# A change to a kernel

A Trainium2 kernel in raw Bass. Each change is traced through the code before it is run; then its result is given, and at the end why.

## The inputs

From the reference program:

~~~python
D_MODEL = 1024
BATCH = 1
SEQ = 256
DEPTH = 2
DEC_BATCH = 8
DEC_SEQ = 8
PAST_LEN = 2048
PAGE_SIZE = 128
MIX_WIDTH = D_MODEL
A_WIDTH = MIX_WIDTH // 2
B_WIDTH = MIX_WIDTH - A_WIDTH
CHUNK_A = 128
A_HEADS = 4
A_HEAD_DIM = A_WIDTH // A_HEADS
B_EXPAND = 128
B_HEADS = B_WIDTH // B_EXPAND
B_DK = B_EXPAND
B_DV = B_WIDTH // B_HEADS
B_QK = B_HEADS * B_DK
CHUNK_B = 64
IN_COLS = 2 * A_WIDTH + 2 * B_QK + 2 * B_WIDTH
SPLITS = [A_WIDTH, 2 * A_WIDTH, 2 * A_WIDTH + B_QK, 2 * A_WIDTH + 2 * B_QK, 2 * A_WIDTH + 2 * B_QK + B_WIDTH]
D_FF = 2816
N_EXPERTS = 8
TOP_K = 2
N_DENSE = (DEPTH + 1) // 2
N_MOE = DEPTH // 2
ALPHA = (2.0 * DEPTH) ** 0.25
BETA = (8.0 * DEPTH) ** -0.25
LN_EPS = 1e-5
RMS_EPS = 1e-6
kernel_name = "hymba_gmlp_hgrn2_deepnorm_adaln_moe_step"
_drawn_inputs = setup_inputs
def setup_inputs(seed: int = 0) -> dict:
    key = jax.random.key(seed)
    ks = jax.random.split(key, 32)
    def nrm(k, shape, scale):
        return jax.random.normal(k, shape, jnp.float32) * scale
    d = D_MODEL
    gate_offset = jnp.concatenate([jnp.zeros((2 * d,), jnp.float32), jnp.ones((d,), jnp.float32),
                                   jnp.zeros((2 * d,), jnp.float32), jnp.ones((d,), jnp.float32)])
    return {
        'x_prompt': nrm(ks[0], (BATCH, SEQ, d), 1.0),
        'x_sample': nrm(ks[1], (DEC_BATCH, DEC_SEQ, d), 1.0),
        'state_hgrn': nrm(ks[2], (DEPTH, DEC_BATCH, B_HEADS, B_DK, B_DV), 0.5),
        'c_prompt': nrm(ks[3], (BATCH, d), 1.0),
        'c_sample': nrm(ks[4], (DEC_BATCH, d), 1.0),
        'w_ada': nrm(ks[5], (DEPTH, d, 6 * d), 0.2 * d ** -0.5),
        'b_ada': nrm(ks[6], (DEPTH, 6 * d), 0.02) + gate_offset,
        'w_in': nrm(ks[7], (DEPTH, d, IN_COLS), d ** -0.5),
        'w_out': nrm(ks[8], (DEPTH, MIX_WIDTH, d), BETA * MIX_WIDTH ** -0.5),
        'a_ln_w': 1.0 + nrm(ks[9], (DEPTH, A_WIDTH), 0.02),
        'a_ln_b': nrm(ks[10], (DEPTH, A_WIDTH), 0.02),
        'a_ws': nrm(ks[11], (DEPTH, A_HEADS, CHUNK_A, CHUNK_A), CHUNK_A ** -0.5),
        'a_bs': 1.0 + nrm(ks[12], (DEPTH, A_HEADS, CHUNK_A), 0.02),
        'lb_logits': nrm(ks[13], (DEPTH, B_QK), 0.5),
        'b_norm_w': 1.0 + nrm(ks[14], (DEPTH, B_DV), 0.02),
        'ln1_w': 1.0 + nrm(ks[15], (DEPTH, d), 0.02),
        'ln1_b': nrm(ks[16], (DEPTH, d), 0.02),
        'ln2_w': 1.0 + nrm(ks[17], (DEPTH, d), 0.02),
        'ln2_b': nrm(ks[18], (DEPTH, d), 0.02),
        'w_ff_gate': nrm(ks[19], (N_DENSE, d, D_FF), d ** -0.5),
        'w_ff_up': nrm(ks[20], (N_DENSE, d, D_FF), d ** -0.5),
        'w_ff_down': nrm(ks[21], (N_DENSE, D_FF, d), BETA * D_FF ** -0.5),
        'w_router': nrm(ks[22], (N_MOE, d, N_EXPERTS), d ** -0.5),
        'e_gate': nrm(ks[23], (N_MOE, N_EXPERTS, d, D_FF), d ** -0.5),
        'e_up': nrm(ks[24], (N_MOE, N_EXPERTS, d, D_FF), d ** -0.5),
        'e_down': nrm(ks[25], (N_MOE, N_EXPERTS, D_FF, d), BETA * D_FF ** -0.5),
    }
def setup_inputs(seed=0):
    import zlib
    import numpy as np
    out = dict(_drawn_inputs(seed))
    spreads = {}
    factors = {'a_ln_w': 8.018, 'a_ln_b': 8.204, 'a_bs': 4.836, 'b_norm_w': 6.038}
    for name, (base, spread) in spreads.items():
        noise = np.random.default_rng([zlib.crc32(name.encode()), seed]).standard_normal(out[name].shape)
        drawn = base * np.exp(spread * noise) if base else spread * noise
        out[name] = __import__('jax').numpy.asarray(drawn.astype(out[name].dtype))
    for name, factor in factors.items():
        out[name] = (out[name] * factor).astype(out[name].dtype)
    return out
~~~

## The kernel

This version passes the check below. Parts that the changes do not touch are left out, as marked.

~~~python
from contextlib import ExitStack
import concourse.bass as bass
from concourse import mybir
ALU = mybir.AluOpType
ACT = mybir.ActivationFunctionType
AX = mybir.AxisListType
F32 = mybir.dt.float32
F32R = mybir.dt.float32r
I32 = mybir.dt.int32
P = 128
class Signal:
    def __init__(self, sem, per=1, base=0):
        self.sem, self.per, self.base = sem, per, base
    def at(self, turn, i=0):
        return turn * self.per + (self.base + i + 1)
def hybrid_trunk(nc, x_prompt, x_sample, state_hgrn, c_prompt, c_sample, w_ada, b_ada, w_in, w_out,
# ... lines 17 to 19 left out
    D = x_prompt.shape[2]
    TP = x_prompt.shape[1]
    NB, DS = x_sample.shape[0], x_sample.shape[1]
    TS = NB * DS
    T = TP + TS
    DEPTH = w_ada.shape[0]
    KD = D // P
# ... lines 27 to 33 left out
    NC = 1 + NB
    TILES = [(0, P), (P, P), (TP, TS)]
    NT = len(TILES)
    CW = 256
    SLOT = KD * CW
    NFC = DFF // CW
    LEVELS = [64, 32, 16, 8, 4, 2, 1]
    NL = len(LEVELS) + 1
    assert TP == 2 * P and D == NFC * 0 + KD * P and DEPTH == 2 and DFF % CW == 0 and DS == 8
    WIN_ORDER = [6, 7, 4, 5, 8, 9, 2, 3, 0, 1, 10, 11]
    ADA_A = 2 * KD * P // CW
    NADA = 6 * D // CW
    NWIN = len(WIN_ORDER)
# ... lines 47 to 55 left out
    MOE_ORDER = []
# ... lines 57 to 75 left out
    NALL = DEPTH * NADA
# ... lines 77 to 83 left out
    group_ada, n = {}, ADA_A
    for key, cnt_ in GROUPS.items():
        group_ada[key] = list(range(n, n + cnt_))
# ... lines 87 to 108 left out
    with ExitStack() as ctx:
        def sb(name, shape, dt=F32, c=ctx):
            return c.enter_context(nc.sbuf_tensor(name, shape, dt))
        def signal(name, per=1, base=0):
            return Signal(ctx.enter_context(nc.semaphore(name)), per, base)
        raw = sb("raw_ring", [P, RAW, SLOT])
        w_hi = sb("w_hi", [P, SPL, SLOT], F32R)
        w_lo = sb("w_lo", [P, SPL, SLOT], F32R)
# ... lines 117 to 123 stand in the diff
        in_seq = sb("in_seq", [TS, NB])
        in_half = sb("in_half", [TS, NB // 2])
# ... lines 126 to 132 stand in the diff
        lnA = sb("lnA", [P, DEPTH, 4 * KD])
# ... lines 134 to 140 stand in the diff
        mixer = ExitStack()
        act_hi = sb("act_hi", [P, KD, T], F32R, c=mixer)
        act_lo = sb("act_lo", [P, KD, T], F32R, c=mixer)
        lvl_mask = sb("lvl_mask", [P, NL - 1, P], c=mixer)
# ... lines 145 to 154 left out
            S = sb("S", [P, H, T], c=c1)
# ... lines 156 to 175 left out
        with ExitStack() as c2:
# ... lines 177 to 179 left out
            with ExitStack() as cx:
                sb("lnx_pad", [P, (NT * NE * P - 4 * T)], c=cx)
                lnx = sb("lnx", [P, 4, T], c=cx)
# ... lines 183 to 185 left out
            sil2 = sb("sil", [P, 2, 512], c=c2)
            aa2 = sb("aa", [P, 2, 512], c=c2)
            sil, aa = (a[:].rearrange("p c n -> p (c n)")[:, 0:2 * T] for a in (sil2, aa2))
            lg = sb("lg", [P, 8, NT, NE], c=c2)
            cmp = sb("cmp", [P, 2, NT, NE, NE], c=c2)
# ... lines 191 to 196 stand in the diff
            with ExitStack() as c4:
                hf = sb("hf", [P, KD, T], c=c4)
# ... lines 199 to 214 left out
        bank = [ctx.enter_context(nc.psum_tensor(f"bank{i}", [P, 512], F32)) for i in range(8)]
# ... lines 216 to 219 left out
        consts = signal("consts")
# ... lines 221 to 226 left out
        hi_ready = signal("hi_ready")
        lo_ready = signal("lo_ready")
# ... lines 229 to 234 stand in the diff
        pool_link = signal("pool_link")
# ... lines 236 to 288 left out
        dev_ready = signal("dev_ready", 2 * KD)
        sq_ready = signal("sq_ready", 2 * KD)
# ... lines 291 to 296 stand in the diff
        xn_ready = signal("xn_ready", 8)
# ... lines 298 to 314 left out
        sel_ready = signal("sel_ready")
# ... lines 316 to 343 left out
        def tiled(ap):
# ... lines 345 to 351 stand in the diff
                return tiled(w_out[l])[:, :, c * CW:(c + 1) * CW]
            if kind == "gate":
                return tiled(w_ff_gate[0])[:, :, c * CW:(c + 1) * CW]
            if kind == "up":
                return tiled(w_ff_up[0])[:, :, c * CW:(c + 1) * CW]
            return tiled(w_ff_down[0])[:, 2 * c:2 * c + 2, :]
# ... lines 358 to 364 stand in the diff
                return tiled(e_down[0, e])[:, c0 // P + 2 * i:c0 // P + 2 * i + 2, :]
            k0, nk = i * KD // parts[b], KD // parts[b]
            return tiled((e_gate if kind == "gate" else e_up)[0, e])[:, k0:k0 + nk, c0:c0 + w]
        def expert_slot(buf, s, kind, b):
            n = D if kind == "down" else EB[b][1]
# ... lines 370 to 377 left out
        def _(sp):
# ... lines 379 to 386 left out
            sp.dma_start(crow[1:NC, :], c_sample).then_inc(crow_in.sem, 16)
# ... lines 388 to 396 left out
            sp.dma_start(w_rt[:], tiled(w_router[0])).then_inc(rows_in.sem, 16)
            for n in range(4, len(loads)):
                load(*loads[n])
            def expert_load(i, before_it):
                e, kind, b, part = MOE_ORDER[i]
                s = moe_raw(i)
                sp.wait_ge(lo_ready.sem, before_it)
                sp.dma_start(expert_slot(raw, s, kind, b), expert_source(e, kind, b, part)).then_inc(raw_in[s].sem, 16)
# ... lines 405 to 413 left out
            for n, (half, t) in enumerate((half, t) for half in range(2) for t in range(NT)):
# ... lines 415 to 418 left out
                sp.wait_ge(out_read[half].sem, t + 1)
# ... lines 420 to 423 left out
        def _(pool):
            count = [0]
            def link(ins):
                count[0] += 1
                ins.then_inc(pool_link.sem, 1)
                pool.wait_ge(pool_link.sem, count[0])
# ... lines 430 to 447 stand in the diff
                nb = P // (2 * h)
                one = ones[:, 0:P // 2].rearrange("p (b j) -> p b j", j=h)
                link(pool.affine_select(out=right, in_=one, compare_op=ALU.is_ge, fill=0.0, base=0,
                                        pattern=[[-2 * h, nb], [0, h]], channel_multiplier=1))
                link(pool.affine_select(out=right, in_=right, compare_op=ALU.is_ge, fill=0.0, base=h - 1,
                                        pattern=[[2 * h, nb], [0, h]], channel_multiplier=-1))
# ... lines 454 to 460 left out
            link(pool.affine_select(out=in_seq[:], in_=ones[0:TS, 0:NB], compare_op=ALU.is_ge, fill=0.0, base=0,
                                    pattern=[[-DS, NB]], channel_multiplier=1))
            link(pool.affine_select(out=in_seq[:], in_=in_seq[:], compare_op=ALU.is_ge, fill=0.0, base=DS - 1,
                                    pattern=[[DS, NB]], channel_multiplier=-1))
            link(pool.tensor_tensor(in_half[:], in_seq[:, 0:NB // 2], in_seq[:, NB // 2:NB], ALU.add))
            link(pool.affine_select(out=same_seq[:].rearrange("p (b s) -> p b s", s=DS),
                                    in_=in_seq[:].unsqueeze(2).to_broadcast([TS, NB, DS]), compare_op=ALU.is_ge,
                                    fill=0.0, base=0, pattern=[[DS, NB], [1, DS]], channel_multiplier=-1))
            link(pool.affine_select(out=lower_e[:], in_=ones[:, 0:NE * NE].rearrange("p (i j) -> p i j", j=NE),
                                    compare_op=ALU.is_ge, fill=0.0, base=-1, pattern=[[1, NE], [-1, NE]],
# ... lines 471 to 476 stand in the diff
                else:
# ... lines 478 to 487 left out
                pool.memset(S[:], 0.0).then_inc(consts.sem, 1)
                pool.wait_ge(ws_read.sem, ws_read.at(l, 0))
                pool.affine_select(out=wsT[:], in_=wsT[:], compare_op=ALU.is_ge, fill=0.0, base=0,
                                   pattern=[[0, H], [1, P]], channel_multiplier=-1).then_inc(ws_masked.sem, 1)
                if l == 0:
                    pool.wait_ge(ada_used.sem, NALL)
# ... lines 494 to 498 left out
                pool.wait_ge(lvl_done.sem, lvl_done.at(l, NL - 2))
# ... lines 500 to 503 left out
                pool.dma_start(st_prompt[l, 0].rearrange("h d v -> d h v"), stp).then_inc(sp_out.sem, 16)
# ... lines 505 to 516 stand in the diff
            return raw_slot(s)
        def chunk_end(key):
            kind, l, c = key
            if kind == "win":
# ... lines 521 to 523 left out
            if kind == "wout":
                return wo_mm.sem, wo_mm.at(l, 2 * c + 1)
            if kind == "gate":
                return g_mm.sem, g_mm.at(c, 1)
# ... lines 528 to 536 stand in the diff
        TOP_K = 2
        H2 = [(half, t) for half in range(2) for t in range(NT)]
# ... lines 539 to 544 left out
        def _(pe):
# ... lines 546 to 551 left out
                pe.matmul(out, wh, xl, start=False, stop=False)
                return pe.matmul(out, wl, xh, start=False, stop=stop)
# ... lines 554 to 583 stand in the diff
                for i in group_ada.get((w, m), []) if l == 0 else []:
                    ada(i)
# ... lines 586 to 607 left out
            def win(l, w):
                wh, wl = split_chunk(("win", l, WIN_ORDER[w]))
                tok = WIN_ORDER[w] // 2 in (1, 4)
                for m in range(NT if tok else 2):
                    pe.wait_ge(proj_read.sem, n_proj[0] - 1)
                    b = proj_bank(n_proj[0])
                    for kk in range(KD):
# ... lines 615 to 618 left out
                        else:
                            cols = slice(m * P, (m + 1) * P)
                            last = split_mm(b[:, 0:T], act_hi[:, kk, :], act_lo[:, kk, :],
                                            wh[:, kk, cols], wl[:, kk, cols], kk == 0, kk == KD - 1)
# ... lines 623 to 628 stand in the diff
                if i:
                    pe.wait_ge(P_read.sem, P_read.at(l, i - 1))
                a, b = (Z, Z) if i < NL - 1 else (k, q)
                small = i == NL - 1 or LEVELS[i] < DS
# ... lines 633 to 637 left out
            def shift(l, i):
                pe.wait_ge(z_ready.sem, z_ready.at(l, KD * i))
                pe.matmul(sum_banks(i)[0][:, 0:T], ones[:], xT[:, 0, :], start=True, stop=True).then_inc(sh_mm.sem, 1)
            def sums(l, i, m):
# ... lines 642 to 644 left out
                pe.wait_ge(dev_ready.sem, dev_ready.at(l, KD * i + m))
                last = pe.matmul(a[:, 0:T], ones[:], xT[:, m, :], start=(m == 0), stop=(m == KD - 1))
                if m == KD - 1:
                    last.then_inc(sum_mm.sem, 1)
                pe.wait_ge(sq_ready.sem, sq_ready.at(l, KD * i + m))
                pe.matmul(b[:, 0:T], ones[:], lnx[:, m % 2, :], start=(m == 0), stop=(m == KD - 1)).then_inc(sq_used.sem, 1)
# ... lines 651 to 661 left out
            pe.wait_ge(consts.sem, 1)
# ... lines 663 to 678 left out
            for l in range(DEPTH):
                for w in range(NWIN):
# ... lines 681 to 689 left out
                    if w == 4:
                        pe.wait_ge(ws_masked.sem, l + 1)
                        for h in range(H):
                            last = pe.matmul(bank[7][0:TS, h * TS:(h + 1) * TS], rep8[:],
                                             wsT[0:DS, h, 0:DS].unsqueeze(1).to_broadcast([DS, NB, DS]),
                                             start=True, stop=True)
                        last.then_inc(ws_T.sem, 1)
# ... lines 697 to 704 stand in the diff
                    if t == 2:
                        pe.wait_ge(proj_read.sem, proj_read.at(l, NEV - 1))
                    b = bank[(6, 7, 1)[t]]
                    bias = bsr[:] if t < 2 else bsr[:, :, 0:DS].unsqueeze(2).to_broadcast([1, H, NB, DS])
                    pe.matmul(b[:, 0:H * n], ones[0:1, :], bias, start=True, stop=False)
# ... lines 710 to 843 left out
            def turn_tokens(i):
                half, t = H2[i]
# ... lines 846 to 862 left out
            for t in range(NT):
                for r0, r1, t0 in rows_of[t]:
                    last = pe.matmul(bank[5][r0:r1, 384 + t * NE:384 + (t + 1) * NE], lgT[:, t0:t0 + r1 - r0], ident[0:NE, 0:NE],
                                     start=True, stop=True)
            last.then_inc(rt_T.sem, 1)
            def places():
                pe.wait_ge(sel_ready.sem, 1)
                for t, t0, n in VTILES:
                    for u in range(t):
                        pe.matmul(bank[6][:, t * NE:(t + 1) * NE], ones[:], sel[:, u, :], start=(u == 0), stop=False)
                    for r0, r1, _ in rows_of[t]:
                        pe.matmul(bank[6][r0:r1, t * NE:(t + 1) * NE], before[0:n, 0:r1 - r0], sel[0:n, t, :],
                                  start=(t == 0), stop=True)
                for t, t0, n in VTILES:
                    last = pe.matmul(bank[6][:, NT * NE:(NT + 1) * NE], ones[0:n, :], sel[0:n, t, :],
# ... lines 878 to 883 left out
            def fill(rd, p, f):
# ... lines 885 to 1035 left out
            for half in range(2):
                pe.wait_ge(y_ready.sem, 2 * half + 2)
# ... lines 1038 to 1043 left out
        def _(act):
            links = [0]
            def link(ins):
                links[0] += 1
                ins.then_inc(act_link.sem, 1)
                act.wait_ge(act_link.sem, links[0])
            done = [0]
            def make_hi(upto):
                while done[0] <= min(upto, NSPLIT - 1):
                    i = done[0]
                    slot = loaded(act, ("w", i))
                    if i >= SPL:
                        act.wait_ge(*chunk_end(split_keys[i - SPL]))
# ... lines 1057 to 1066 stand in the diff
                    act.activation(lnx[:, 2, :], sum_banks(i)[0][:, 0:T], ACT.Copy, scale=1.0 / P).then_inc(sh_ready.sem, 1)
                    act.activation(warm[:], eps[:, 0:1], ACT.Sqrt)
                act.wait_ge(dev_ready.sem, dev_ready.at(l, KD * i + m))
                if m >= 2:
                    act.wait_ge(sq_used.sem, sq_used.at(l, KD * i + m - 2))
                act.activation(lnx[:, m % 2, :], xT[:, m, :], ACT.Square).then_inc(sq_ready.sem, 1)
            def deviation(l, i):
                act.wait_ge(sum_mm.sem, sum_mm.at(l, i))
                a = sum_banks(i)[0][:, 0:T]
                act.activation(lnx[:, 3, :], a, ACT.Copy, scale=1.0 / D).then_inc(md_ready.sem, 1)
                act.activation(lnx[:, 2, :], a, ACT.Square, scale=1.0 / D).then_inc(msq_ready.sem, 1)
                act.wait_ge(var_ready.sem, var_ready.at(l, i))
                act.activation(nmean[:], nmean[:], ACT.Sqrt, bias=eps[:, 0:1]).then_inc(sd_ready.sem, 1)
            def tokens_high(i):
                half, t = H2[i]
                act.wait_ge(h2_T.sem, i + 1)
                act.activation(tok_hi[:, t, 512 * half:512 * half + 512], bank[1 + i % 4][:, :], ACT.Copy).then_inc(h2_hi.sem, 1)
            def modulated(l, i, out):
                sh, sc = 3 * KD * i, 3 * KD * i + KD
                for a in range(4):
                    if (l, i) == (0, 0):
                        act.wait_ge(mod_read.sem, mod_read.at(0, 0))
# ... lines 1089 to 1099 left out
                    if (l, i) != (DEPTH - 1, 1):
                        ks = slice(2 * a, 2 * a + 2)
                        act.wait_ge(hp_ready.sem, hp_ready.at(l, 4 * i + a))
                        act.wait_ge(hs_ready.sem, hs_ready.at(l, 4 * i + a))
                        act.activation(act_hi[:, ks, :], out[:, ks, :], ACT.Copy).then_inc(h_hi.sem, 1)
                    elif a >= 2:
                        tokens_high(a - 2)
            def expert_hi(rd, first, upto):
                for i in range(first, min(upto, NR - 1) + 1):
# ... lines 1109 to 1112 left out
                    act.activation(w_hi[:, (NSPLIT + i) % SPL, :], raw[:, s, :], ACT.Copy).then_inc(hi_ready.sem, 1)
# ... lines 1114 to 1123 left out
            for l in range(DEPTH):
                modulated(l, 0, hmix)
                base = split_index[("win", l, WIN_ORDER[0])]
                for w in range(NWIN):
                    make_hi(min(base + w + 2, base + NWIN - 1))
                    what, half = WIN_ORDER[w] // 2, WIN_ORDER[w] % 2
# ... lines 1130 to 1150 left out
                    if w == 2:
                        act.wait_ge(ws_T.sem, ws_T.at(l, 0))
                        act.activation(wsT[:].rearrange("p h t -> p (h t)"), bank[7][:, :], ACT.Copy).then_inc(ws_read.sem, 1)
# ... lines 1154 to 1167 left out
                act.wait_ge(D_ready.sem, D_ready.at(l, NL - 1))
                act.activation(D_[:], D_[:], ACT.Exp).then_inc(E_ready.sem, 1)
                for t, t0, n in VTILES:
                    act.wait_ge(kd_T.sem, kd_T.at(l, t))
                    act.activation(kd[0:n, t, :], bank[3 + t][0:n, :], ACT.Copy).then_inc(kd_ready.sem, 1)
                act.wait_ge(sp_mm.sem, sp_mm.at(l, 0))
                act.activation(kdsp[:, NT * AW:SLOT], bank[6][:, :], ACT.Copy).then_inc(sp_ready.sem, 1)
                act.wait_ge(mx_read.sem, mx_read.at(l, 2))
                act.activation(act_hi[:, 0:H, :], ug[:, 0:H, :], ACT.Copy).then_inc(mix_hi.sem, 1)
                base = split_index[("wout", l, 0)]
# ... lines 1178 to 1186 left out
                def mixed(t):
                    _, t0, n = VTILES[t]
                    act.wait_ge(ob_ready.sem, ob_ready.at(l, t))
                    act.activation(act_hi[:, H:2 * H, t0:t0 + n], ug[:, H:2 * H, t0:t0 + n], ACT.Copy).then_inc(mix_hi.sem, 1)
# ... lines 1191 to 1235 left out
            act.activation(lgT[:], bank[5][0:NE, 0:T], ACT.Copy).then_inc(rt_row.sem, 1)
            tokens_high(2)
            act.activation(spread[:, 0:2, 0:P], ident[:].unsqueeze(1).to_broadcast([P, 2, P]), ACT.Copy)
            act.activation(spread[0:TS, 2, P - TS:P], ident[0:TS, 0:TS], ACT.Copy).then_inc(spread_ready.sem, 1)
# ... lines 1240 to 1250 left out
            def gathered(rd, p, f):
                act.wait_ge(gx_mm.sem, gx_mm.at(rd, NF * p + f))
                act.activation(xg_hi[p % 2][:, 2 * f:2 * f + 2, :].rearrange("p k s -> p (k s)"),
                               bank[gather_bank(p, f)][:, :], ACT.Copy).then_inc(xg_hi_ready.sem, 1)
# ... lines 1255 to 1263 left out
            def turned(rd, e, b):
# ... lines 1265 to 1269 left out
                act.activation(aT_hi[:].rearrange("p j s -> p (j s)")[:, 0:w], bank[7][:, 0:w], ACT.Copy).then_inc(ea_hi.sem, 1)
# ... lines 1271 to 1277 left out
            def experts(rd):
# ... lines 1279 to 1285 left out
                for e in range(NE):
# ... lines 1287 to 1299 left out
                    for b in range(1, NEB):
# ... lines 1301 to 1315 left out
                        if b == 2:
# ... lines 1317 to 1321 left out
                            act.activation(GT[:, TP:T], bank[0][:, 2 * MW + P - TS:2 * MW + P], ACT.Copy).then_inc(GT_read.sem, 1)
# ... lines 1323 to 1345 left out
            for t, t0, n in VTILES:
                act.wait_ge(out_T.sem, NT + t + 1)
                act.activation(xtok[0:n, t, D // 2:D], bank[(6, 7, 0)[t]][0:n, :], ACT.Copy).then_inc(out_read[1].sem, 1)
        @block.vector
        def _(dve):
            links = [0]
            def link(ins):
                links[0] += 1
                ins.then_inc(dve_link.sem, 1)
                dve.wait_ge(dve_link.sem, links[0])
            done = [0]
            def make_lo(upto):
                while done[0] <= min(upto, NSPLIT - 1):
                    i = done[0]
                    dve.wait_ge(hi_ready.sem, i + 1)
                    dve.tensor_tensor(w_lo[:, i % SPL, :], raw_slot(landed["w", i][0]),
                                      w_hi[:, i % SPL, :].bitcast(F32), ALU.subtract).then_inc(lo_ready.sem, 1)
                    done[0] += 1
            def expert_lo(rd, first, upto):
                for i in range(first, min(upto, NR - 1) + 1):
                    s, r = moe_raw(i), (NSPLIT + i) % SPL
                    dve.wait_ge(hi_ready.sem, rd * NR + (NSPLIT + i + 1))
                    dve.tensor_tensor(w_lo[:, r, :], raw[:, s, :], w_hi[:, r, :].bitcast(F32),
                                      ALU.subtract).then_inc(lo_ready.sem, 1)
# ... lines 1370 to 1373 left out
            def center(l, i, m):
# ... lines 1375 to 1377 left out
                dve.tensor_tensor(xT[:, m, :], xT[:, m, :], lnx[:, 2, :], ALU.subtract).then_inc(dev_ready.sem, 1)
            def quarter(row, a):
                return row.unsqueeze(1).to_broadcast([P, 2, T])
            def minus_mean(l, i, a):
                ks = slice(2 * a, 2 * a + 2)
                link(dve.tensor_tensor(xT[:, ks, :], xT[:, ks, :], quarter(lnx[:, 3, :], a), ALU.subtract))
            def deviation(l, i):
                dve.wait_ge(dev_ready.sem, dev_ready.at(l, KD * i + KD - 1))
                dve.wait_ge(msq_ready.sem, msq_ready.at(l, i))
                dve.wait_ge(sq_used.sem, sq_used.at(l, KD * i + KD - 1))
                dve.scalar_tensor_tensor(nmean[:], sum_banks(i)[1][:, 0:T], 1.0 / D, lnx[:, 2, :], ALU.mult,
                                         ALU.subtract).then_inc(var_ready.sem, 1)
                minus_mean(l, i, 0)
                dve.wait_ge(sd_ready.sem, sd_ready.at(l, i))
                link(dve.reciprocal(nmean[:], nmean[:]))
# ... lines 1393 to 1399 stand in the diff
                sh, sc = 3 * KD * i, 3 * KD * i + KD
                def low(a):
                    ks = slice(2 * a, 2 * a + 2)
                    dve.wait_ge(h_hi.sem, h_hi.at(l, 4 * i + a))
                    dve.tensor_tensor(act_lo[:, ks, :], out[:, ks, :], act_hi[:, ks, :].bitcast(F32),
                                      ALU.subtract).then_inc(h_lo.sem, 1)
# ... lines 1406 to 1409 left out
                for a in range(4):
                    ks = slice(2 * a, 2 * a + 2)
# ... lines 1412 to 1414 left out
                    dve.tensor_tensor(samples(out[:, ks, TP:T]), samples(out[:, ks, TP:T]), per_seq(sh + 2 * a, 2),
                                      ALU.add).then_inc(hs_ready.sem, 1)
# ... lines 1417 to 1426 left out
                for kk in range(KD):
                    last = dve.tensor_scalar(xT[:, kk, :], xT[:, kk, :], lnA[:, src, w0 + kk:w0 + kk + 1],
                                             lnA[:, src, w0 + KD + kk:w0 + KD + kk + 1], ALU.mult, ALU.add)
                last.then_inc(x_ready.sem, 1)
# ... lines 1431 to 1437 stand in the diff
                ins = dve.tensor_scalar(modT[:, sc:sc + KD, :], modT[:, sc:sc + KD, :], 1.0, None, ALU.add)
                if (l, part) != (0, 0):
                    link(ins)
# ... lines 1441 to 1445 left out
                    ins = dve.tensor_tensor(scale, scale, w, ALU.mult)
                ins.then_inc(mod_read.sem, 1)
                dve.wait_ge(mod_read.sem, mod_read.at(l, part))
            def gated(m, b, gt, ready, read):
                dve.scalar_tensor_tensor(xT[:, m, 0:TP], b[:, 0:TP], modT[:, gt + m, 0:1], xT[:, m, 0:TP], ALU.mult, ALU.add)
                tmp = nmean[:, m % 2 * TS:(m % 2 + 1) * TS]
                dve.tensor_tensor(tmp.rearrange("p (b s) -> p b s", s=DS), b[:, TP:T].rearrange("p (b s) -> p b s", s=DS),
                                  modT[:, gt + m, 1:NC].unsqueeze(2).to_broadcast([P, NB, DS]), ALU.mult).then_inc(*read)
                dve.wait_ge(*ready)
                return dve.tensor_tensor(xT[:, m, TP:T], xT[:, m, TP:T], tmp, ALU.add)
            def add_channels(l):
                for a in range(2):
                    ks = slice(4 * a, 4 * a + 4)
                    link(dve.tensor_tensor(samples(hf[:, ks, TP:T]), samples(accT[:, ks, TP:T]), per_seq(5 * KD + 4 * a, 4), ALU.mult))
                    dve.tensor_tensor(xT[:, ks, TP:T], xT[:, ks, TP:T], hf[:, ks, TP:T], ALU.add)
                    for m in range(4 * a, 4 * a + 4):
                        dve.scalar_tensor_tensor(xT[:, m, 0:TP], accT[:, m, 0:TP], modT[:, 5 * KD + m, 0:1], xT[:, m, 0:TP],
                                                 ALU.mult, ALU.add).then_inc(z_ready.sem, 1)
                        if m >= 2:
# ... lines 1465 to 1477 stand in the diff
            link(dve.tensor_tensor(lt[:, 4, :], l0, l1, ALU.max))
            link(dve.tensor_tensor(lt[:, 0, :], l0, lt[:, 4, :], ALU.subtract))
            link(dve.tensor_tensor(lt[:, 1, :], l1, lt[:, 4, :], ALU.subtract))
# ... lines 1481 to 1486 left out
            link(dve.tensor_tensor(lt[:, 2:4, :], lt[:, 2:4, :], lt[:, 5:6, :].to_broadcast([P, 2, H]), ALU.mult))
            link(dve.tensor_tensor(lt[:, 3, :], lt[:, 2, :], lt[:, 3, :], ALU.add))
            link(dve.tensor_tensor(lbv[:, 1, 0, :], lt[:, 3, :], lt[:, 2, :], ALU.subtract))
            link(dve.tensor_tensor(lbv[:, 0, 0, :], lt[:, 2, :], lt[:, 2, :], ALU.subtract))
# ... lines 1491 to 1497 stand in the diff
                def take(i):
# ... lines 1499 to 1507 left out
                for w in range(NWIN):
# ... lines 1509 to 1513 left out
                    if w == 2:
# ... lines 1515 to 1519 left out
                        dve.tensor_scalar(k[:], fe[:], -1.0, 1.0, ALU.mult, ALU.add).then_inc(fg_ready.sem, 1)
                    if w == 3:
                        dve.wait_ge(lf_ready.sem, lf_ready.at(l))
                        dve.wait_ge(consts.sem, 3 + l)
# ... lines 1524 to 1528 left out
                        take(w - 6)
                    if w == 5:
# ... lines 1531 to 1536 stand in the diff
                        i = w - 4
                        hb = LEVELS[i]
                        n = T if hb < DS else TP
                        if i:
                            dve.wait_ge(Z_ready.sem, Z_ready.at(l, i - 1))
                        b4, d4 = blocks(bc, n, hb), blocks(D_, n, hb)
# ... lines 1543 to 1548 stand in the diff
                        if i:
                            dve.wait_ge(lvl_done.sem, lvl_done.at(l, i - 1))
# ... lines 1551 to 1577 left out
                dve.wait_ge(P_read.sem, P_read.at(l, NL - 1))
# ... lines 1579 to 1586 left out
                dve.wait_ge(D_ready.sem, D_ready.at(l, NL - 1))
# ... lines 1588 to 1592 left out
                dve.wait_ge(E_ready.sem, E_ready.at(l, NL - 1))
# ... lines 1594 to 1598 left out
                def expand(h):
# ... lines 1600 to 1602 left out
                    dve.tensor_tensor(iexp[h % 2], itok[0:TS, 2, hs].unsqueeze(1).to_broadcast([TS, NB // 2, P]),
                                      in_half[:].unsqueeze(2).to_broadcast([TS, NB // 2, P]), ALU.mult).then_inc(ix_ready.sem, 1)
                def summed(t):
                    n = VTILES[t][2]
                    dve.wait_ge(osq_ready.sem, osq_ready.at(l, t))
                    ins = dve.tensor_reduce(ms[0:n, t, :], osq[0:n, t % 2, :].rearrange("p (h v) -> p h v", v=P), AX.X, ALU.add)
                    if t:
                        ins.then_inc(osum_ready.sem, 1)
# ... lines 1611 to 1615 left out
                def scaled(t):
                    n = VTILES[t][2]
                    dve.tensor_tensor(vtok[0:n, t, :].rearrange("p (h v) -> p h v", v=P),
                                      bank[(1, 2, 5)[t]][0:n, :].rearrange("p (h v) -> p h v", v=P),
                                      rs[0:n, t, 0:H].unsqueeze(2).to_broadcast([n, H, P]), ALU.mult).then_inc(on_ready.sem, 1)
# ... lines 1621 to 1626 left out
                def low_b(t):
                    _, t0, n = VTILES[t]
                    dve.wait_ge(mix_hi.sem, mix_hi.at(l, 1 + t))
                    dve.tensor_tensor(act_lo[:, H:2 * H, t0:t0 + n], ug[:, H:2 * H, t0:t0 + n],
                                      act_hi[:, H:2 * H, t0:t0 + n].bitcast(F32), ALU.subtract).then_inc(mix_lo.sem, 1)
# ... lines 1632 to 1639 left out
                base = split_index[("wout", l, 0)]
# ... lines 1641 to 1644 left out
                dve.tensor_tensor(act_lo[:, 0:H, :], ug[:, 0:H, :], act_hi[:, 0:H, :].bitcast(F32),
                                  ALU.subtract).then_inc(mix_lo.sem, 1)
# ... lines 1647 to 1685 left out
                if l == 0:
                    at = {key: split_index[(key[0], 0, key[1])] for key in FFN_ORDER}
                    def gather_down(c):
                        for m in range(KD):
                            i = KD * c + m
                            dve.wait_ge(d_mm.sem, i + 1)
                            if c < NFC - 2:
                                if c:
                                    dve.wait_ge(d_added.sem, d_added.at(c - 1, m))
                                    ins = dve.tensor_tensor(accT[:, m, :], accT[:, m, :], bank[5 + i % 3][:, 0:T], ALU.add)
                                else:
                                    ins = dve.tensor_copy(accT[:, m, :], bank[5 + i % 3][:, 0:T])
                                ins.then_inc(d_added.sem, 1)
# ... lines 1699 to 1747 left out
            def tokens_low(i):
                half, t = H2[i]
# ... lines 1750 to 1802 left out
            def gathered(rd, p, f):
                dve.wait_ge(xg_hi_ready.sem, xg_hi_ready.at(rd, NF * p + f))
                ks = slice(2 * f, 2 * f + 2)
# ... lines 1806 to 1943 left out
~~~

## The check

Each version is built for the chip and then run in the instruction-level simulator with its race detector on. The run must end, and the outputs must be finite and agree with the reference within bounds. A version can fail by a data race, a semaphore race, a deadlock, NaN or inf, wrong values, a read of memory that it has not written, or a refusal by the build. The simulator fills memory that was never written with NaN and refuses most reads of bytes that still belong to an earlier tile.

## Change 1, to the kernel above

~~~diff
--- before.py
+++ after.py
@@ -117,7 +117,6 @@
         xT = sb("xT", [P, KD, T])
         ident = sb("ident", [P, P])
         ones = sb("ones", [P, P])
-        before = sb("before", [P, P])
         col_iota = sb("col_iota", [P, P])
         rep8 = sb("rep8", [DS, TS])
         same_seq = sb("same_seq", [TS, TS])
@@ -126,7 +125,6 @@
         lower_e = sb("lower_e", [P, NE, NE])
         eps = sb("eps", [P, 2])
         cT = sb("cT", [P, KD, 32])
-        pick = sb("pick", [P, NC])
         NV = NM + 4 * KD + H + 1
         vecT = sb("vecT", [P, DEPTH, NV])
         lbv = sb("lbv", [P, DEPTH, 2, H])
@@ -134,7 +132,8 @@
         fold = sb("fold", [P, KD, NC])
         warm = sb("warm", [P, 1])
         modT = sb("modT", [P, NM, NC])
-        nmean = sb("nmean", [P, T])
+        wide = sb("wide", [P, 2 * CW])
+        nmean = wide[:, 0:T]
         w_rt = sb("w_rt", [P, KD, NE])
         V_ADA, V_LN1W, V_LN1B, V_LN2W, V_LN2B = 0, NM, NM + KD, NM + 2 * KD, NM + 3 * KD
         V_LB, V_BN = NM + 4 * KD, NM + 4 * KD + H
@@ -191,6 +190,7 @@
             red = sb("red", [P, 8, NT], c=c2)
             wslot = sb("wslot", [P, NE], c=c2)
             cnt = sb("cnt", [P, 16], c=c2)
+            before = sb("before", [P, P], c=c2)
             spread = sb("spread", [P, NT, P + 2 * NE], F32R, c=c2)
             lgT = sb("lgT", [NE, T], c=c2)
             rounds_i = sb("rounds_i", [P, 1], I32, c=c2)
@@ -229,6 +229,8 @@
         ada_used = signal("ada_used")
         ada_row = signal("ada_row")
         ada_T = signal("ada_T")
+        ada_sum = signal("ada_sum")
+        order_ready = signal("order_ready")
         mod_read = signal("mod_read", 2)
         dve_link = signal("dve_link")
         act_link = signal("act_link")
@@ -291,6 +293,7 @@
         sq_used = signal("sq_used", 2 * KD)
         sum_mm = signal("sum_mm", 2)
         md_ready = signal("md_ready", 2)
+        less_mean = signal("less_mean", 2 * 3)
         msq_ready = signal("msq_ready", 2)
         var_ready = signal("var_ready", 2)
         sd_ready = signal("sd_ready", 2)
@@ -345,7 +348,7 @@
             return ap.rearrange("(k p) n -> p k n", p=P)
         def chunk_source(kind, l, c):
             if kind == "ada":
-                return tiled(w_ada[l])[:, :, c * CW:(c + 1) * CW]
+                return tiled(w_ada[l])[:, c % 2 * KD // 2:(c % 2 + 1) * KD // 2, c // 2 * 2 * CW:(c // 2 + 1) * 2 * CW]
             if kind == "win":
                 return tiled(w_in[l])[:, :, c * CW:(c + 1) * CW]
             if kind == "wout":
@@ -358,7 +361,7 @@
         def slot_as(slot, kind):
             if kind == "down":
                 return slot.rearrange("p (j n) -> p j n", n=D)
-            return slot.rearrange("p (k n) -> p k n", n=CW)
+            return slot.rearrange("p (k n) -> p k n", n=2 * CW if kind == "ada" else CW)
         def expert_source(e, kind, b, i):
             c0, w = EB[b]
             if kind == "down":
@@ -430,18 +433,9 @@
             link(pool.memset(ident[:], 0.0))
             link(pool.affine_select(out=ident[:], in_=ident[:], compare_op=ALU.not_equal, fill=1.0, base=0,
                                     pattern=[[-1, P]], channel_multiplier=1))
-            link(pool.memset(cT[:], 0.0))
-            link(pool.memset(pick[:], 0.0))
-            for g in range(4):
-                ins = pool.affine_select(out=pick[:], in_=pick[:], compare_op=ALU.not_equal, fill=1.0, base=-32 * g,
-                                         pattern=[[-1, NC]], channel_multiplier=1)
-                if g < 3:
-                    link(ins)
-            ins.then_inc(consts.sem, 1)
+            pool.memset(cT[:], 0.0).then_inc(consts.sem, 1)
             pool.wait_ge(consts.sem, 1)
             link(pool.memset(ones[:], 1.0))
-            link(pool.affine_select(out=before[:], in_=ones[:], compare_op=ALU.is_ge, fill=0.0, base=-1,
-                                    pattern=[[1, P]], channel_multiplier=-1))
             link(pool.memset(lvl_mask[:], 0.0))
             for i, h in enumerate(LEVELS):
                 right = lvl_mask[:, i, :].rearrange("p (b two j) -> p b two j", two=2, j=h)[:, :, 1, :]
@@ -471,6 +465,15 @@
                                     channel_multiplier=0))
             link(pool.memset(eps[:, 0:1], LN_EPS))
             pool.memset(eps[:, 1:2], RMS_EPS).then_inc(consts.sem, 1)
+            def minus_mean(l, i):
+                pool.wait_ge(md_ready.sem, md_ready.at(l, i))
+                pool.wait_ge(sq_ready.sem, sq_ready.at(l, KD * i + KD - 1))
+                pool.wait_ge(dev_ready.sem, dev_ready.at(l, KD * i + KD - 1))
+                pool.wait_ge(sum_mm.sem, sum_mm.at(l, i))
+                for a in range(1, 4):
+                    ks = slice(2 * a, 2 * a + 2)
+                    pool.tensor_tensor(xT[:, ks, :], xT[:, ks, :], lnx[:, 3, :].unsqueeze(1).to_broadcast([P, 2, T]),
+                                       ALU.subtract).then_inc(less_mean.sem, 1)
             for l in range(DEPTH):
                 if l == 0:
                     pool.wait_ge(hs_ready.sem, 1)
@@ -505,12 +508,18 @@
                 for h in range(H):
                     pool.wait_ge(st_new.sem, st_new.at(l, h))
                     pool.dma_start(st_sample[l, :, h].rearrange("b d v -> d b v"), states[h]).then_inc(st_out[h].sem, 16)
+                minus_mean(l, 0)
+                if l == 0:
+                    minus_mean(l, 1)
             pool.wait_ge(sp_out.sem, 16 * DEPTH)
             pool.wait_ge(cv_out.sem, 32 * DEPTH)
             for h in range(H):
                 pool.wait_ge(st_out[h].sem, 16 * DEPTH)
+            pool.affine_select(out=before[:], in_=ones[:], compare_op=ALU.is_ge, fill=0.0, base=-1,
+                               pattern=[[1, P]], channel_multiplier=-1).then_inc(order_ready.sem, 1)
             pool.wait_ge(x_ready.sem, x_ready.at(DEPTH - 1, 0))
             pool.memset(accT[:], 0.0).then_inc(sc_read.sem, 1)
+            minus_mean(DEPTH - 1, 1)
         def loaded(eng, key):
             s, value = landed[key]
             eng.wait_ge(raw_in[s].sem, value)
@@ -528,9 +537,9 @@
             if kind == "up":
                 return u_mm.sem, u_mm.at(c, 1)
             return d_mm.sem, d_mm.at(c, KD - 1)
-        TWO_BANKS = group_ada[6, 0][0]
-        def ada_bank(i):
-            return (6, 5 if ADA_A <= i < TWO_BANKS else 7)[i % 2]
+        FREE_7 = group_ada[5, 2][0] // 2
+        def ada_bank(p):
+            return (6, 5 if ADA_A // 2 <= p < FREE_7 else 7)[p % 2]
         def gather_bank(p, f):
             return (0, 7, 3, 4)[f] if p == 0 else 0
         sel, comb, posm = lg[:, 3], lg[:, 5], lg[:, 6]
@@ -554,30 +563,24 @@
             adas = [0]
             def ada(i):
                 w = slot_as(loaded(pe, ("ada", i)), "ada")
-                before_it = [j for j in range(i) if ada_bank(j) == ada_bank(i)]
-                if before_it:
-                    pe.wait_ge(ada_row.sem, before_it[-1] + 1)
-                if i == TWO_BANKS + 1 - TWO_BANKS % 2:
+                p, half = divmod(i, 2)
+                before_it = [j for j in range(p) if ada_bank(j) == ada_bank(p)]
+                if half == 0 and before_it:
+                    pe.wait_ge(ada_sum.sem, before_it[-1] + 1)
+                if half == 0 and p == FREE_7 + 1 - FREE_7 % 2:
                     pe.wait_ge(ws_read.sem, ws_read.at(0, 1))
-                b = bank[ada_bank(i)]
-                for kk in range(KD):
-                    g = kk % 4
-                    last = pe.matmul(b[32 * g:32 * g + 32, 0:CW], cT[:, kk, :], w[:, kk, :],
-                                     start=(kk < 4), stop=(kk >= KD - 4))
+                b = bank[ada_bank(p)]
+                for g in range(4):
+                    last = pe.matmul(b[32 * g:32 * g + 32, :], cT[:, 4 * half + g, :], w[:, g, :],
+                                     start=(half == 0), stop=(half == 1))
                 last.then_inc(ada_used.sem, 1)
-                if i - adas[0] == 1:
+                if half == 0 and p - adas[0] == 1:
                     ada_turn()
             def ada_turn():
-                i = adas[0]
-                l, c = divmod(i, NADA)
-                if l and c == 0:
-                    pe.wait_ge(mod_read.sem, mod_read.at(0, 1))
-                if l == 0 and c == ADA_A:
-                    pe.wait_ge(mod_read.sem, mod_read.at(0, 0))
-                pe.wait_ge(ada_row.sem, i + 1)
-                for m in range(2):
-                    o = (2 * c + m) * NC
-                    last = pe.matmul(bank[0][:, o:o + NC], nmean[:, m * P:(m + 1) * P], pick[:], start=True, stop=True)
+                p = adas[0]
+                pe.wait_ge(ada_row.sem, p + 1)
+                for m in range(4):
+                    last = pe.transpose(bank[ada_bank(p)][:, m * P:(m + 1) * P], wide[:, m * P:(m + 1) * P], ident[:])
                 last.then_inc(ada_T.sem, 1)
                 adas[0] += 1
             def ada_group(l, w, m):
@@ -623,6 +626,8 @@
                     last.then_inc(proj.sem, 1)
                     n_proj[0] += 1
                     ada_group(l, w, m)
+                    if (l, w, m) == (0, NWIN - 1, 0):
+                        ada_turn()
             def level(l, i):
                 if i < NL - 1:
                     pe.wait_ge(Z_ready.sem, Z_ready.at(l, i))
@@ -697,8 +702,6 @@
                     if w > NWIN - NL:
                         level(l, w - (NWIN - NL) - 1)
                 level(l, NL - 1)
-                if l == 0:
-                    ada_turn()
                 pe.wait_ge(vn_ready.sem, vn_ready.at(l))
                 pe.wait_ge(ws_read.sem, ws_read.at(l, 1))
                 for t, t0, n in VTILES:
@@ -1057,10 +1060,13 @@
                     act.activation(w_hi[:, i % SPL, :], slot, ACT.Copy).then_inc(hi_ready.sem, 1)
                     done[0] += 1
             def ada_rows(i):
+                p, half = divmod(i, 2)
+                if half == 0:
+                    return
                 act.wait_ge(ada_used.sem, i + 1)
-                if i:
-                    act.wait_ge(ada_T.sem, i)
-                act.activation(nmean[:, 0:CW], bank[ada_bank(i)][:, 0:CW], ACT.Copy).then_inc(ada_row.sem, 1)
+                if p:
+                    act.wait_ge(ada_T.sem, p)
+                act.activation(wide[:], bank[ada_bank(p)][:, :], ACT.Copy).then_inc(ada_row.sem, 1)
             def squares(l, i, m):
                 if m == 0:
                     act.wait_ge(sh_mm.sem, sh_mm.at(l, i))
@@ -1393,7 +1399,7 @@
             def normalise(l, i, a):
                 ks = slice(2 * a, 2 * a + 2)
                 if a:
-                    minus_mean(l, i, a)
+                    dve.wait_ge(less_mean.sem, less_mean.at(l, 3 * i + a - 1))
                 dve.tensor_tensor(xT[:, ks, :], xT[:, ks, :], quarter(nmean[:], a), ALU.mult).then_inc(xn_ready.sem, 1)
                 dve.wait_ge(xn_ready.sem, xn_ready.at(l, 4 * i + a))
             def modulate(l, i, out):
@@ -1431,7 +1437,7 @@
                 dve.wait_ge(x_ready.sem, x_ready.at(src, 1 - i))
             def modulation(l, part):
                 a, b = (0, 2 * KD) if part == 0 else (2 * KD, NM)
-                dve.wait_ge(ada_T.sem, DEPTH * NADA if l else b * P // CW)
+                dve.wait_ge(ada_sum.sem, NALL // 2 if l else b * P // (2 * CW))
                 bias = vecT[:, l, V_ADA + a:V_ADA + b].unsqueeze(2).to_broadcast([P, b - a, NC])
                 link(dve.tensor_tensor(modT[:, a:b, :], bank[0][:, a * NC:b * NC].rearrange("p (m c) -> p m c", c=NC), bias, ALU.add))
                 sc = 4 * KD if part else KD
@@ -1465,13 +1471,28 @@
                             center(l, 1, m - 2)
                 center(l, 1, KD - 2)
                 center(l, 1, KD - 1)
+            def ada_sums(p):
+                c = p % (NADA // 2)
+                dve.wait_ge(ada_T.sem, p + 1)
+                dve.tensor_reduce(bank[0][:, 4 * NC * c:4 * NC * (c + 1)].rearrange("p (m c) -> p m c", c=NC),
+                                  bank[ada_bank(p)][:, :].rearrange("p (m g c) -> p m c g", m=4, g=4)[:, :, 0:NC, :],
+                                  AX.X, ALU.add).then_inc(ada_sum.sem, 1)
+            def ada_turned(l, w):
+                groups = [(w, m) for m in range(KD)] if l == 0 else []
+                for p in [i // 2 - 1 for g in groups for i in group_ada.get(g, []) if i % 2 == 0 and i > ADA_A]:
+                    ada_sums(p)
+                if (l, w) == (0, NWIN - 1):
+                    ada_sums(NALL // 2 - 1)
             dve.wait_ge(first_T.sem, 1)
             dve.tensor_copy(cT[:, :, 0:NC], bank[3][:, 0:KD * NC].rearrange("p (k c) -> p k c", c=NC)).then_inc(first_read.sem, 1)
+            ada_sums(0)
             for i, (t, half) in enumerate((t, half) for t in range(NT) for half in range(2)):
                 t0, n = TILES[t]
                 dve.wait_ge(first_T.sem, i + 2)
                 dve.tensor_copy(xT[:, 4 * half:4 * half + 4, t0:t0 + n],
                                 bank[1 + i % 2][:, 0:4 * n].rearrange("p (k t) -> p k t", t=n)).then_inc(first_read.sem, 1)
+                if i == 1:
+                    ada_sums(1)
             dve.wait_ge(first_T.sem, 2 * NT + 2)
             link(dve.tensor_copy(vecT[:], bank[4][:, 0:DEPTH * NV].rearrange("p (l v) -> p l v", v=NV)))
             l0, l1 = vecT[:, 0, V_LB:V_LB + H], vecT[:, 1, V_LB:V_LB + H]
@@ -1491,7 +1512,9 @@
             link(dve.tensor_scalar(lbv[:, :, 1, :], lbv[:, :, 0, :], -1.0, 1.0, ALU.mult, ALU.add))
             for l in range(DEPTH):
                 if l == 0:
+                    ada_sums(2)
                     make_lo(1)
+                    ada_sums(3)
                     modulation(0, 0)
                 modulate(l, 0, hmix)
                 base = split_index[("win", l, WIN_ORDER[0])]
@@ -1531,6 +1554,8 @@
                         dve.wait_ge(ws_T.sem, ws_T.at(l, 1))
                         dve.tensor_tensor(wsS[:], bank[7][0:TS, 0:H * TS].rearrange("p (h t) -> p h t", h=H),
                                           same_seq[:].unsqueeze(1).to_broadcast([TS, H, TS]), ALU.mult).then_inc(ws_read.sem, 1)
+                    if not 4 <= w < NL + 3:
+                        ada_turned(l, w)
                     def blocks(ap, n, hb):
                         return ap[:, :, 0:n].rearrange("p h (b j) -> p h b j", j=2 * hb)
                     if w >= 4 and w - 4 < NL - 1:
@@ -1543,6 +1568,7 @@
                         mid = b4[:, :, :, hb - 1:hb].to_broadcast([P, H, n // (2 * hb), hb])
                         dve.tensor_tensor(d4[:, :, :, 0:hb], mid, b4[:, :, :, 0:hb], ALU.subtract)
                         dve.tensor_tensor(d4[:, :, :, hb:2 * hb], b4[:, :, :, hb:2 * hb], mid, ALU.subtract).then_inc(D_ready.sem, 1)
+                        ada_turned(l, w)
                         if l == 0 and w == 5:
                             modulation(0, 1)
                         dve.wait_ge(E_ready.sem, E_ready.at(l, i))
~~~

### Trace

1. Hunks, in order.
 - `before` moves into scope `c2`; `pick` goes; `nmean` becomes `wide[:, 0:T]` of a [128, 512] tile.
 - New semaphores: `ada_sum`, `order_ready`, `less_mean` (6 per layer).
 - `chunk_source` and `slot_as`: an ada chunk is now 4 k-tiles by 512 columns.
 - Pool: constants trimmed; `minus_mean` added; `before` built after layer 1's stores.
 - `ada_bank` goes by pair, with `FREE_7` in place of `TWO_BANKS`; PE accumulates pairs and transposes them back into the same bank; the final turn moves to `(0, 11, 0)`.
 - ACT copies a full bank to `wide` on odd chunks only.
 - DVE: `normalise` waits for `less_mean`; `ada_sums` and `ada_turned` reduce into bank 0; `modulation` waits for `ada_sum`.

2. Chunk shapes. KD = 8 and CW = 256, so SLOT = 2048 = 4·512. For c = 0 the source is k 0:4, columns 0:512; c = 1 is k 4:8, same columns; c = 23 is k 4:8, columns 5632:6144 = 6D. Matmul uses `cT[:, 4 * half + g, :]` with `w[:, g, :]`, so half 1 uses k 4..7. The product matches.

3. Accumulation. For pair 0, four matmuls with `start=(half == 0)` go to quadrants 0, 32, 64, 96, 512 fp32 each: one bank. Half 1 has start False and adds. The Trainium skill's PSUM page says that a first matmul clears bits for a bank by written quadrants; the four quadrants are disjoint, so no start spoils another. Every row is written, because `cT` is 32 wide, zeroed, and its first 9 columns are then filled. `wide` is thus fully defined.

4. Transpose and sum. `pe.transpose(bank[...][:, m*P:(m+1)*P], wide[:, m*P:(m+1)*P], ident[:])` places at column m·128 + 32g + c the partial g of sequence c. The DVE view `"p (m g c) -> p m c g"`, m = g = 4, gives c = 32, cut to 9, and reduces the innermost axis g. Output [128, 4, 9] lands at columns 36c; c = 11 ends at 432, inside bank 0. One PSUM input, fp32 output: legal. Is overwriting the bank that ACT read a race? PE first waits `ada_row` p + 1. Closed.

5. Counts. ADA_A = 8 chunks, 4 pairs. `modulation(0,0)` waits 16·128/512 = 4; `ada_sums(0)` to `(3)` precede it. `modulation(0,1)` waits 12; layer 1 waits 24. The old code needed all 8 first turns before `modulation(0, 0)`, so a final turn of the initial group stands in the omitted PE lines. Then adas = 4 at chunk 8 (no turn), chunk 10 turns pair 4. DVE's filter `i % 2 == 0 and i > ADA_A` gives 10 → pair 4, then 46 → pair 22, and `ada_sums(23)` at w = 11. The counts agree.

6. Reuse of the two banks. `ada(2p)` waits `ada_sum` ≥ p − 1, pair p − 2's sum. For p = 2 that is pair 0, turned at chunk 2; DVE sums it straight after cT. For p = 3 the sum of pair 1 stands after two x copies needing `first_T` 3. Could PE reach chunk 6 before issuing those transposes? That order is in omitted lines. Within windows, the sum belonging to chunk 2p − 2 runs at DVE's `ada_turned(0, w)`. With both chunks in one window's last m, `proj` is already incremented, and the call stands before `lvl_done` for that level, so no cycle shows. `GROUPS` is left out, so a spread over m = 0 and m = 1 of a three-part window cannot be excluded.

7. `modulation(0,1)` at w = 5 waits `ada_sum` ≥ 12, which only DVE increments. It needs chunk 24 in a window up to 5. `GROUPS` decides it and is not printed. If pairs 12 to 15 were summed earlier, they overwrite only columns 0:144, part 0, already consumed. No harm there.

8. Bank 0 ordering: PE's removed `mod_read` waits guarded PE writes against DVE reads. DVE is now both writer and reader, in program order, with `dve.wait_ge(ada_sum.sem, ...)` before reading and `dve.wait_ge(mod_read.sem, ...)` at modulation's end. Closed.

9. Banks 5 and 7. The first odd p ≥ `FREE_7` is `FREE_7 + 1 - FREE_7 % 2`; it waits `ws_read.at(0, 1)`, which DVE posts at w = 5 before its `ada_turned`. Other users of bank 5 near then are omitted.

10. Late banks 6 and 7. The old final `ada_turn` after `level(l, NL - 1)` is gone. Do the bias matmuls into banks 6 and 7 race with `ada_sums(22)` and `(23)`? PE waits `vn_ready` and, in level 7, `P_read.at(l, 6)`. Level 6 itself is issued at w = 11. The increments of both are omitted, so this ordering stays unproven rather than broken. The final turn itself waits `ada_row` 24, which needs chunk 47 issued by `(11, 0)`; again `GROUPS`.

11. `wide` lifetime. ACT rewrites it after `ada_T` p, so PE has read the earlier pair. DVE's later `nmean` writes follow `ada_sums(23)`, which waits `ada_T` 24. Closed.

12. Pool `minus_mean`. Pool writes xT 2:8; DVE's own subtraction covers 0:2. Readers of xT: ACT squares, covered by `sq_ready` for m = 7; PE sums, covered by `sum_mm` on the last deviation matmul; DVE centering, covered by `dev_ready`. `lnx[:, 3, :]` is covered by `md_ready`. Values: (0,0) gives 1..3, (0,1) 4..6, (1,0) 7..9, (1,1) 10..12; DVE asks 6l + 3i + a. They match. Could Pool in layer 0 hold up PE? Its two calls come after layer 0's state stores, and the following Pool work belongs to layer 1. The operands are SBUF only, legal on Pool. Closed for this placement.

13. `before`. `order_ready` is incremented but no printed line waits for it, while `places()` reads `before` after `sel_ready` only. Is it ordered? Pool issues the select, then the accT memset, then `minus_mean(1, 1)`. The Trainium skill's PSUM page calls GpSimd's queue strict FIFO, and the GPSIMD page says each core finishes its share of N before N + 1, and an instruction completes when all eight have. So `less_mean` 10 implies that the select's writes landed. DVE waits for that in `normalise(1, 1, 1)`, before modulating and selecting, then `sel_ready` reaches PE. The cross-core warning concerns a Pool reader of another core's output; no later Pool instruction reads `before`. Ordered.

14. Do `before`'s bytes in `c2` still belong to a mixer tile? Pool has passed `minus_mean(1, 0)`, hence `sum_mm.at(1, 0)`, after the layer 1 output projection whose operands came from mixer tiles, and after all state and `cv_out` stores. Its source `ones` is outside that scope. No live mixer reader is visible.

15. Space: permanent bytes per partition change by 768 − 36 − 512 = +220, and `c2` grows by 512. Small.

16. Weighing. No printed line produces a certain fault. The remaining risks, in the order met, are a PE/DVE cycle through `ada_sum` (steps 6, 7), then a bank 6 or 7 race (step 10); all rest on omitted schedules. The riskiest new access is the read of `before`, closed by `dve.wait_ge(less_mean.sem, less_mean.at(l, 3 * i + a - 1))`. The forecast is a pass, with deadlock as the first alternative.

Verdict before the run: it passes the check (chance of passing: 70 in 100).

### Result

The version failed with a data race.

~~~text
RaceCondition: Single-core race (core 0)
READ(before) without proper synchronization with prior op WRITE(before) which is Pool instruction #80, but this READ is only synchronized with Pool instructions through #79.
Prior Instruction I-1546 :  PL TensorScalarAffineSelect wait:S[st_out3]>=32 out=[dt.float32@before_set:[[128, 128], [1, 128]]] in=[R[Pool_zero], dt.float32@ones_set:[[128, 128], [1, 128]]] base=-1 pattern=[[1, 128]] channel_multiplier=-1 compare_op=AluOpType.is_ge fill_value=nan  update:S[order_ready]++1
Current Instruction I-6218 :  PE Matmult wait:S[sel_ready]>=1 out=[dt.float32@bank6_set:[[512, 128], [1, 8]]] in=[dt.float32@lg_set+72:[[192, 128], [1, 8]], dt.float32@before_set:[[128, 128], [1, 128]]] start_tensor_calc=True stop_tensor_calc=True tile_size=(128, 128) tile_position=(0, 0) 
~~~

## Trying a fix

The PE matmul into `bank6`, the first `before` matmul of `places()`, waits `sel_ready` 1. That orders it through Pool #79; the `affine_select` writing `before` is #80. Step 13 raised this read but closed it wrongly: `minus_mean(DEPTH - 1, 1)`, counts 10 to 12 of `less_mean`, serves the norm whose centering `add_channels` starts after adding `accT`, so after the experts, whereas `places()` routes before them. Before routing only counts 7 to 9 are due, and Pool issues those ahead of the select; #79 is likely the last of them. Moving the build from the start, under `consts`, set this off. PE must see `order_ready`, which no printed line awaits. The wait belongs in `places()`, before any use of `before`; one on DVE ahead of `sel_ready` would serve through it.

~~~diff
--- before.py
+++ after.py
@@ -870,4 +870,5 @@
             last.then_inc(rt_T.sem, 1)
             def places():
+                pe.wait_ge(order_ready.sem, 1)
                 pe.wait_ge(sel_ready.sem, 1)
                 for t, t0, n in VTILES:
~~~

`order_ready` is raised once, by the select itself, so a wait for 1 orders every later PE read of `before` after its write. Pool reaches the select after layer 1's stores and `minus_mean(1, 0)`, and before its wait for `x_ready`; none of these needs `places()`, so no cycle shows. No space or other count changes. The remaining risk is a second fault behind this one, in the expert part or in the last norm's Pool subtraction. A pass is likely. Chance of passing: 85 in 100.

The patched version passed the check.

The run confirms that the added PE wait closes the reported race and that no second fault shows in the simulator; the patched version was not run on a chip. It cures the fault and takes back no part of the change. The alternative that the try names, a DVE wait ahead of `sel_ready`, was not tested. "only counts 7 to 9 are due" holds for layer 1; counts 1 to 6 were due earlier. The try's order of `places()`, the experts and `add_channels` rests on call sites that are left out, as does in part its finding of no cycle.

## Why change 1 failed

A read by one engine is ordered after another engine's write only by a wait that covers that write's completion. Before the change, `link` made Pool wait for the write of `before`, so every later Pool signal carried it, among them the last `consts` increment. The moved write signals only `order_ready`, and no wait on the way to PE's read covered it: that read was ordered only through Pool #79, ahead of the select. A `link` at the new place alone would not have ordered it.

On a chip too, nothing in that chain would have made PE wait for the select, so the order would have rested on timing; whether the read would come too early there was not run.

The trace in hindsight. Step 13 noted that "no printed line waits for it", then rested the order on `normalise(1, 1, 1)` "before modulating and selecting". The printed index rule says otherwise: the wait `x_ready.at(src, 1 - i)` and Pool's wait for `x_ready.at(DEPTH - 1, 0)` ahead of the accT memset show that the norm before layer 1's routing has index 0. Its `less_mean` counts come from subtractions that Pool issues before the select, so even the FIFO argument had nothing to carry. Step 16 then repeated the mistake as the closing line.

Step 6 also overstates: "`ada(2p)` waits `ada_sum` ≥ p − 1" fails at p = 5, the first pair in bank 5 if `FREE_7` lies above 5, where `before_it` is empty and no such wait is issued. In that case it fails again at the first odd pair back in bank 7: there `before_it[-1]` is 3, so the wait is only `ada_sum` ≥ 4, beside the `ws_read` wait of step 9.

The deadlock and the bank 6 or 7 race left open in steps 6, 7 and 10 rest on lines that the patched version shares; it met neither in the simulator.

To carry over. When a change moves a write out of a chain of completion waits, check that the chain of waits before each read on another engine covers the write at its new place. The write's own semaphore serves, waited on directly or through another engine; before trusting another signal in its place, check by its indices that it is raised only after the write has completed and that the reader's chain waits for it before the read.
